# A change to a kernel

A Trainium2 kernel in raw Bass. Each change is traced through the code before it is run; then its result is given, and at the end why.

## The inputs

From the reference program:

~~~python
D_MODEL = 1024
BATCH = 1
SEQ = 512
DEPTH = 1
GRID_W = 64
CTX_LEN = 256
GLA_HEADS = 4
GLA_DK = 64
GLA_DV = 128
GLA_KEY = GLA_HEADS * GLA_DK
GLA_VAL = GLA_HEADS * GLA_DV
GLA_RANK = 16
GLA_CHUNK = 64
GATE_NORMALIZER = 16.0
POOL_WINDOWS = (2, 4, 8, 16)
POOL_GROUPS = 4
POOL_CH = 128
POOL_WIDTH = POOL_GROUPS * POOL_CH
N_BRANCHES = 2
N_EXPERTS = 16
D_EXPERT = 1024
EC_CAPACITY = 2
EPS = 1e-6
CTX_COLS = (GLA_KEY, GLA_VAL, GLA_RANK, GLA_RANK)
N_CTX_COLS = GLA_KEY + GLA_VAL + 2 * GLA_RANK
ALL_COLS = (N_CTX_COLS, GLA_KEY, GLA_VAL, POOL_WIDTH, N_BRANCHES * D_MODEL)
D_IN = N_CTX_COLS + GLA_KEY + GLA_VAL + POOL_WIDTH + N_BRANCHES * D_MODEL
DEPTH_2 = 2
HEAD_DIM = 64
ROPE_THETA = 10000.0
NORM_EPS = 1e-6
QUERY_BLOCK = 128
N_MEM = 256
SWA_HEADS = 8
SWA_KV_HEADS = 2
SWA_WINDOW = 128
NSA_HEADS = 8
NSA_KV_GROUPS = 2
NSA_CMP_BLOCK = 32
NSA_CMP_STRIDE = 16
NSA_SEL_BLOCK = 64
NSA_N_SEL = 16
NSA_WINDOW = 512
NSA_FORCE_BONUS = 1e4
MLA_HEADS = 8
N_BRANCH = 3
def setup_inputs(seed=0):
    out = dict(first_inputs(seed))
    for name, value in second_inputs(seed + 1).items():
        if name != "x":
            out[name + "_2"] = value
    return out
def setup_inputs(seed=0):
    import zlib
    import numpy as np
    out = dict(_drawn_inputs(seed))
    spreads = {}
    factors = {'ctx': 2.72,
     'c_ctx': 3.761,
     'norm1_g': 6.382,
     'norm2_g': 7.023,
     'b_decay': 6.935,
     'gla_norm_g': 8.0,
     'swa_sinks_2': 5.187,
     'nsa_pe_k_2': 8.0,
     'nsa_pe_v_2': 2.712,
     'mla_q_norm_2': 4.65,
     'mla_kv_norm_2': 2.802,
     'norm_xattn_2': 3.425}
    for name, (base, spread) in spreads.items():
        noise = np.random.default_rng([zlib.crc32(name.encode()), seed]).standard_normal(out[name].shape)
        drawn = base * np.exp(spread * noise) if base else spread * noise
        out[name] = jnp.asarray(drawn.astype(out[name].dtype))
    for name, factor in factors.items():
        out[name] = (out[name] * factor).astype(out[name].dtype)
    return out
~~~

## The kernel

This version passes the check below. Parts that the changes do not touch are left out, as marked.

~~~python
from contextlib import ExitStack
import concourse.bass as bass
from concourse import mybir
import numpy as np
F32 = mybir.dt.float32
I32 = mybir.dt.int32
U32 = mybir.dt.uint32
ALU = mybir.AluOpType
ACT = mybir.ActivationFunctionType
AX = mybir.AxisListType
P = 128
T, D, CTX, MEM = 512, 1024, 256, 256
KD, TT = D // P, T // P
# ... lines 14 to 16 left out
E, CAP, FE = 16, 2 * T // 16, 1024
LAYERS = 2
HEADS, HD = 8, 64
# ... lines 20 to 22 left out
NFF = FF // P
# ... lines 24 to 26 left out
SLOT = 8
# ... lines 28 to 35 left out
FF_SLOT = (TILES_LAYER - NFF * 16 - 4 * 48) // SLOT
def slots_of(tiles):
    return -(-tiles // SLOT)
SLOTS_ONE, SLOTS_EXPERT, SLOTS_LAYER = slots_of(TILES_ONE), TILES_EXPERT // SLOT, slots_of(TILES_LAYER)
SLOTS_MEM = TILES_MEM // SLOT
LAYER_AT = [SLOTS_ONE + E * SLOTS_EXPERT, SLOTS_ONE + E * SLOTS_EXPERT + SLOTS_LAYER - SLOTS_MEM]
SLOTS = LAYER_AT[1] + SLOTS_LAYER
MORE = 6
def ring_places():
# ... lines 45 to 48 left out
    place += [order[i % RING] for i in range(SLOTS - LAYER_AT[0])]
    last, before, count, used = {}, [], [], {}
# ... lines 51 to 56 left out
PLACE, BEFORE, LANDINGS = ring_places()
# ... lines 58 to 63 left out
ONE, N_ONE = numbered([
    ("ada", 1), ("adaT", 1), ("pool", 4), ("k", 4), ("r", 2), ("z0", 2), ("q", 2), ("v", 6), ("poolw", 4), ("t0", 2),
    ("z1", 2), ("pm0", 2), ("pm1", 2), ("t1", 2), ("z2", 2), ("pm2", 2), ("pm3", 2), ("t2", 2),
# ... lines 67 to 72 stand in the diff
LATE_AT = [[]] + [LATE[0:4]] + [LATE[4 + 3 * j:7 + 3 * j] for j in range(4)] + [[], []]
LAYS = [numbered([(name, n) for name, n in [
    ("a_fm", 5), ("v", 4),
    ("kcvc", 2), ("b_f0", 2), ("b_f1", 2), ("b_f2", 2),
# ... lines 77 to 80 left out
LAY_SHIFT = [-(LAY_BASE[l] + LAYS[l][0]["b_f2"]) % 3 for l in range(LAYERS)]
# ... lines 82 to 84 left out
LAY_FIXED = {LAYS[0][0]["v"] + 1: 6, LAYS[0][0]["v"] + 2: 7, LAYS[0][0]["v"] + 3: 6, LAYS[0][0]["b_f2"] + 1: 7}
# ... lines 86 to 100 left out
def columns(parts):
    at, n = {}, 0
    for name, width in parts:
        at[name] = (n, width)
        n += width
    return at, n
# ... lines 107 to 128 left out
    add = np.full((TT, P, CB), MASKED / 10, np.float32)
# ... lines 130 to 157 left out
def two_blocks(nc, stream, xT_d, ctxT_d, memT_d, pos_d, cst_d, cs1_d, cse_d, inv_d, pr1_d, pr2_d, out_d):
    ctx = ExitStack()
    with ctx:
# ... lines 161 to 175 left out
        bank = ctx.enter_context(nc.psum_tensor("bank", [P, 8, 512], F32))
# ... lines 177 to 206 left out
        mixT = carve(2048, "p (m t) -> p m t", m=4)
# ... lines 208 to 239 left out
        def slot_tile(p):
            return ring[:, p, :] if p < RING else more[:, p - RING, :]
        where[0] = 0
        cosT, sinT, cosM, sinM = [carve(T) for _ in range(4)]
        pr2 = carve(N_PR2)
        Q = carve(4096, "p (m t) -> p m t", m=8)
# ... lines 246 to 255 left out
        turn1 = carve(T)
        turn2 = carve(T)
        rot = carve(2 * T, "p (b n) -> p b n", b=2)
# ... lines 259 to 298 left out
        hq = h[:, :, :].rearrange("p (u k) (v t) -> p u k v t", u=2, v=2)
# ... lines 300 to 327 left out
        made1, taken1 = sem("made1"), sem("taken1")
        made2, taken2 = sem("made2"), sem("taken2")
# ... lines 330 to 372 left out
        rot_made = sem("rot_made")
# ... lines 374 to 385 left out
        mprod_made, mpart_taken, msnap_made = sem("mprod_made"), sem("mpart_taken"), sem("msnap_made")
        msum_made, mhead_made, mtail_made = sem("msum_made"), sem("mhead_made"), sem("mtail_made")
# ... lines 388 to 390 left out
        class Numbers:
            def __init__(self, first, made_sem, taken_sem, base, shift=0, fixed=None):
                self.first, self.made_sem, self.taken_sem = first, made_sem, taken_sem
                self.base, self.shift, self.fixed = base, shift, fixed or {}
            def no(self, name, t=0):
                return self.first[name] + t
            def bank(self, n):
                return bank[:, self.fixed.get(n, BANK0 + (self.base + n + self.shift) % BANKS), :]
            def wait_made(self, eng, n):
                eng.wait_ge(self.made_sem, self.base + n + 1)
            def wait_taken(self, eng, n):
                eng.wait_ge(self.taken_sem, self.base + n + 1)
# ... lines 403 to 464 left out
        SECTION = [[u for u in UNITS if u["sec"] == s] for s in range(4)]
# ... lines 466 to 468 left out
        def _(sp):
# ... lines 470 to 481 left out
            for s in range(SLOTS):
                if BEFORE[s] is not None:
                    wait_free(BEFORE[s])
                elif s >= RING:
                    sp.wait_ge(made1, ONE["out"] + 1)
                sp.dma_start(slot_tile(PLACE[s]), stream[s]).then_inc(landed[PLACE[s]], 16)
        @block.tensor
        def _(pe):
            class Weights:
# ... lines 491 to 493 left out
                def tile(self, n=1):
                    s = self.pos // SLOT
                    assert (self.pos + n - 1) // SLOT == s
                    if s == self.seen:
                        pe.wait_ge(landed[PLACE[s]], 16 * LANDINGS[s])
                        self.seen += 1
                    a = slot_tile(PLACE[s])[:, (self.pos % SLOT) * P:(self.pos % SLOT + n) * P]
                    self.pos += n
                    return a
                def need(self, s):
                    while self.seen <= s:
                        pe.wait_ge(landed[PLACE[self.seen]], 16 * LANDINGS[self.seen])
                        self.seen += 1
                def done(self):
                    if self.held:
                        return
                    n = self.pos // SLOT - self.back
                    self.back += n
                    self.owed += n
# ... lines 513 to 518 left out
            def mm(out, lhsT, rhs, start, stop, loose=False, free=True):
                ins = pe.matmul(out, lhsT, rhs, start=start, stop=stop, skip_group_check=loose)
                if W.owed and free and not stop:
                    ins.then_inc(slot_read, W.owed)
                    W.owed = 0
                return ins
# ... lines 525 to 528 left out
            def gemm(n, rhs, nk, width=T, m=P, normed=None):
                b = begin(n)
                for k in range(nk):
                    if normed is not None:
                        pe.wait_ge(normed[0], normed[1] + k + 1)
                    ins = mm(b[0:m, 0:width], W.tile(), rhs(k), k == 0, k == nk - 1)
                ins.then_inc(N[0].made_sem, 1)
                W.done()
            def token_part(n, quads, lhs, ks, width):
                for k in ks:
                    ins = mm(N[0].bank(n)[:, 0:width], lhs(k), quads[k][:, 0:width], k == 0, k == len(quads) - 1)
                if ks[-1] == len(quads) - 1:
                    ins.then_inc(N[0].made_sem, 1)
            def gemm_tok(n0, lhs, count, nk, width):
                quads = [W.tile(4) for _ in range(nk)]
                for m in range(count):
                    b = begin(n0 + m)
                    for k in range(nk):
                        ins = mm(b[:, 0:width], lhs(k, m), quads[k][:, 0:width], k == 0, k == nk - 1)
                    ins.then_inc(N[0].made_sem, 1)
                W.done()
            def ms_sum(key, width=T):
# ... lines 551 to 555 left out
                mm(bank[:, MS_BANK, 0:width], c_("ones"), sq[:, 0, 0:width], True, False, free=False)
                pe.wait_ge(squared, sq0 + nk)
                mm(bank[:, MS_BANK, 0:width], c_("ones"), sq[:, 1, 0:width], False, True).then_inc(ms_made, 1)
            def product(b, lhs, rhs, count, first, told, after=None):
                for k in range(count):
                    ins = mm(b[:, 0:H2], lhs(k), rhs(k), first and k == 0, k == count - 1, loose=True)
# ... lines 562 to 567 stand in the diff
                    q = 12 * l + 4 * b + i
                    assert W.pos == s0 * SLOT
                    if l and b == 2 and i == 2:
# ... lines 571 to 573 left out
                    W.need(s0)
                    tiles = lambda f, u: (lambda k: slot_tile(PLACE[s0 + f])[:, P * (4 * u + k):P * (4 * u + k + 1)])
                    otiles = lambda f, u: (lambda k: slot_tile(PLACE[s0 + 2])
# ... lines 577 to 585 stand in the diff
                        pe.wait_ge(mpart_taken, 11 * (q - 1) + 10)
                    product(bank[:, 1, :], sums(1), lambda k: xfold[1][:, k, :], 4, True, mprod_made)
                    product(bank[:, 2, :], sums(0), lambda k: xfold[0][:, k, :], 4, True, mprod_made)
                    if i == 0:
                        pe.wait_ge(o_out, l * 16 + 4 * b + 4)
                    W.need(s0 + 2)
                    product(bank[:, 5, :], otiles(0, 0), lambda k: oq[:, 0, k, 0, :], 2, True, mprod_made)
# ... lines 593 to 595 left out
                    product(bank[:, 3, :], osums(1), lambda k: ofold[:, 1, k, :], 2, True, mprod_made)
                    product(bank[:, 6, :], osums(0), lambda k: ofold[:, 0, k, :], 2, True, mprod_made)
                    pe.wait_ge(msnap_made, 2 * q + 1)
                    product(bank[:, 0, :], tiles(0, 1), lambda k: hq[:, 1, k, 0, :], 4, False, mprod_made)
                    pe.wait_ge(msum_made, 3 * q + 2)
                    pe.wait_ge(mpart_taken, 11 * q + 1)
                    product(bank[:, 1, :], sums(2), lambda k: xfold[2][:, k, :], 4, False, mprod_made)
                    pe.wait_ge(msum_made, 3 * q + 3)
                    W.pos += SLOT
                    W.done()
                    pe.wait_ge(mpart_taken, 11 * q + 2)
                    product(bank[:, 2, :], sums(3), lambda k: hq[:, 1, k, 1, :], 4, False, mprod_made)
                    pe.wait_ge(msnap_made, 2 * q + 2)
                    product(bank[:, 5, :], otiles(0, 1), lambda k: oq[:, 1, k, 0, :], 2, False, mprod_made)
                    pe.wait_ge(mpart_taken, 11 * q + 3)
                    product(bank[:, 3, :], osums(2), lambda k: ofold[:, 2, k, :], 2, False, mprod_made)
                    pe.wait_ge(mpart_taken, 11 * q + 4)
                    product(bank[:, 6, :], osums(3), lambda k: oq[:, 1, k, 1, :], 2, False, mprod_made)
                    pe.wait_ge(mpart_taken, 11 * q + 5)
                    product(bank[:, 1, :], tiles(1, 1), lambda k: xfold[3][:, k, :], 4, False, mprod_made)
                    pe.wait_ge(mpart_taken, 11 * q + 8)
                    product(bank[:, 3, :], otiles(1, 1), lambda k: ofold[:, 3, k, :], 2, False, mprod_made)
                    W.pos += 2 * SLOT
                    W.done()
            def out_round(l, r):
                s0 = LAYER_AT[l] + OUT_SLOT + 4 * r
                q = 2 * l + r
                assert W.pos == s0 * SLOT
                W.need(s0 + 3)
                tiles = lambda f, g, u: (lambda k: slot_tile(PLACE[s0 + 2 * f + g])[:, P * (4 * u + k):P * (4 * u + k + 1)])
# ... lines 626 to 659 left out
            def gate_up_pair(l, p):
                s0 = FF_AT[l] + 4 + 4 * p
# ... lines 662 to 664 left out
                tiles = lambda f, g, u: (lambda k: slot_tile(PLACE[s0 + 2 * f + g])[:, P * (4 * u + k):P * (4 * u + k + 1)])
# ... lines 666 to 694 left out
                for g in range(2):
                    pe.wait_ge(part_taken, 11 * q + 3 + g)
                    product(bank[:, 4 + g, :], sums(3, g), lambda k: hq[:, 1, k, 1, :], 4, False, prod_made)
                for g in range(2):
                    pe.wait_ge(part_taken, 11 * q + 6 + g)
                    product(bank[:, 2 + g, :], tiles(1, g, 1), lambda k: hfold[:, 3, k, :], 4, False, prod_made)
                W.pos += 2 * SLOT
                W.done()
            def down_pair(l, p):
                s0 = FF_AT[l] + 2 * NFF + 6 * p
                q = l * 4 + p
                assert W.pos == s0 * SLOT
                W.need(s0 + 2)
                tiles = lambda half, u: (lambda i: slot_tile(PLACE[s0 + 3 * half + i // 4])
# ... lines 709 to 715 left out
                product(bank[:, 0, :], tiles(0, 0), lambda f: act_q[:, f, 0, 0, :], HF, True, down_made)
# ... lines 717 to 720 left out
                product(bank[:, 1, :], tiles(0, 1), lambda f: act_q[:, f, 1, 0, :], HF, True, down_made)
# ... lines 722 to 724 left out
                W.need(s0 + 5)
                W.pos += 3 * SLOT
                W.done()
                if q:
                    pe.wait_ge(down_taken, 7 * (q - 1) + 7)
                product(bank[:, 2, :], sums(1), fold(1), HF, True, down_made)
                product(bank[:, 3, :], sums(0), fold(0), HF, True, down_made)
                pe.wait_ge(down_taken, 7 * q + 3)
                product(bank[:, 2, :], sums(2), fold(2), HF, False, down_made)
                pe.wait_ge(down_taken, 7 * q + 4)
                product(bank[:, 3, :], sums(3), lambda f: act_q[:, f, 1, 1, :], HF, False, down_made)
                pe.wait_ge(down_taken, 7 * q + 5)
                def read(f):
                    if f % 4 == 3 or f == HF - 1:
# ... lines 739 to 745 stand in the diff
                for j in range(4):
                    ins = mm(b[32 * j:32 * j + 32, :], c2[:, k, :], W.tile(4), k == 0, k == KD - 1, loose=True)
                return ins
            ada_bank = begin(n1("ada"))
            def first_sums(i, width):
                for k in range(KD):
                    pe.wait_ge(x_squared, KD * i + k + 1)
                    mm(bank[:, 3 + i, 0:width], c_("ones"), sq[:, k % 2, 0:width], k == 0, k == KD - 1, free=False
                       ).then_inc(x_summed, 1)
            for k in range(KD):
                ins = ada_step(ada_bank, k)
                if k < KD - 1:
                    W.done()
# ... lines 759 to 761 left out
            ins.then_inc(made1, 1)
            W.done()
# ... lines 764 to 768 left out
            ins.then_inc(made1, 1)
            xh = lambda k: h[:, k, :]
            ch = lambda k: hc[:, k, :]
            for g in range(4):
                gemm(n1("pool", g), xh, KD, normed=(h_made, 0) if g == 0 else None)
            pe.wait_ge(h_made, 2 * KD)
            def gemm2(n):
                ws = [W.tile() for _ in range(KD)]
                for i, (src, w) in enumerate(((xh, T), (ch, CTX))):
                    b = begin(n + i)
                    for k in range(KD):
                        ins = mm(b[:, 0:w], ws[k], src(k), k == 0, k == KD - 1)
                    ins.then_inc(made1, 1)
                W.done()
# ... lines 783 to 786 left out
            def decay_in(d):
                for i, (o, w) in enumerate(((CTX, T), (0, CTX))):
                    b = begin(n1(f"z{d}", i))
                    mm(b[:, 0:w], pr1[:, wuo + P * d:wuo + P * (d + 1)], rbuf[:, o:o + w], True, True
                       ).then_inc(made1, 1)
            def keys_turned(d):
                pe.wait_ge(kd_made, d + 1)
                for i, (a, b_) in enumerate(((0, 4), (4, 6))):
# ... lines 795 to 797 left out
                    ins.then_inc(made1, 1)
            def pool_merge(t):
                gemm(n1(f"pm{t}", 0), xh, KD)
                gemm(n1(f"pm{t}", 1), lambda k: mixT[:, k, :], 4)
            N[0].wait_taken(pe, n1("r", 1))
            decay_in(0)
            gemm(n1("q", 0), xh, KD)
            gemm(n1("q", 1), xh, KD)
            quads = [W.tile(4) for _ in range(KD)]
            for m in range(6):
                b = begin(n1("v", m))
                for k in range(KD):
                    lhs = hc[:, k, P * m:P * m + P] if m < 2 else h[:, k, P * (m - 2):P * (m - 1)]
                    ins = mm(b, lhs, quads[k], k == 0, k == KD - 1)
                ins.then_inc(made1, 1)
            W.done()
            pwo = PR1["poolw"][0]
            for g in range(4):
                b = begin(n1("poolw", g))
                pe.wait_ge(pooled, g + 1)
                mm(b, pr1[:, pwo + P * g:pwo + P * (g + 1)], pT[:, g, :], True, True).then_inc(made1, 1)
            keys_turned(0)
            N[0].wait_taken(pe, n1("poolw", 3))
            for d in range(1, 4):
                decay_in(d)
                pool_merge(2 * d - 2)
# ... lines 824 to 829 stand in the diff
                    c = i if dr == 0 else (3 - i if i < 4 else 15 - i)
                    r = slice(64 * (c % 2), 64 * (c % 2) + 64)
                    for hh in range(4):
                        half = slice(64 * (hh % 2), 64 * (hh % 2) + 64)
                        ins = mm(b[half, P * (hh // 2):P * (hh // 2) + P],
# ... lines 835 to 842 stand in the diff
                hh, m = u // 4, u % 4
                pe.wait_ge(masked, u + 1)
                for dr in range(2):
                    ins = mm(bank[:, hh, P * m:P * (m + 1)], vall[:, 2 + m, P * hh:P * (hh + 1)], pmask[:, u % 2, dr, :],
# ... lines 847 to 849 left out
                for dr in range(2):
                    for c in (2 * m, 2 * m + 1):
                        i = 4 + c if dr == 0 else 11 - c
                        ins = mm(bank[:, hh, CHUNK * c:CHUNK * (c + 1)], SS[r, 2 * dr + hh // 2, i, :],
# ... lines 854 to 857 left out
            def head_sum(hh):
# ... lines 859 to 861 left out
                mm(bank[:, MS_BANK, :], c_("ones"), osq[:, hh, :], True, True).then_inc(o_summed, 1)
            for u in range(17):
                if u < 16:
# ... lines 865 to 867 left out
                    for dr in range(2):
                        d = 2 * dr + hh // 2
                        ins = mm(b[:, P * dr:P * (dr + 1)], km[r, d, P * m:P * (m + 1)], qm[r, d, P * m:P * (m + 1)],
                                 True, True, loose=True)
# ... lines 872 to 878 stand in the diff
            gemm(n1("pm7", 0), xh, KD)
            head_sum(3)
            gemm(n1("pm7", 1), lambda k: mixT[:, k, :], 4)
            for t in range(8):
                for i, k in LATE_AT[t]:
                    ins = ada_step(bank[:, 4 - i, :], k)
                    if k < KD - 1:
                        W.done()
                    else:
                        ins.then_inc(late_made, 1)
                        W.done()
# ... lines 890 to 896 left out
                gemm(n1("merge", 2 * t), xh, KD)
                if t == 0:
                    pe.wait_ge(o_made, 4)
                gemm(n1("merge", 2 * t + 1), lambda k: oT[:, k, :], 4)
            N[0].wait_taken(pe, n1("merge", 15))
            for t in range(8):
                if t == 3:
                    ms_sum(("m", 0), MEM)
                gemm(n1("out", t), lambda k: y[:, k, :], KD)
            ms_sum("rms_2")
            pe.wait_ge(h_made, 3 * KD)
            for j in range(4):
                for k in range(KD):
                    ins = mm(bank[:, j, 0:MEM], W.tile(), mem0[:, k, :], k == 0, k == KD - 1)
                ins.then_inc(kv_made, 1)
                W.done()
            pe.wait_ge(h_made, 4 * KD)
            for m in range(TT):
                for half in range(2):
# ... lines 916 to 918 left out
                    ins.then_inc(made1, 1)
# ... lines 920 to 925 left out
            ins.then_inc(made1, 1)
# ... lines 927 to 930 left out
            ins.then_inc(made1, 1)
# ... lines 932 to 942 left out
            ins.then_inc(made1, 1)
# ... lines 944 to 972 left out
            def square_sum(t):
                pe.wait_ge(both_squared, t + 1)
                mm(bank[:, 0, :], c_("ones"), sq[:, t % 2, :], t == 0, t == KD - 1, free=False).then_inc(both_summed, 1)
            def both(b, lhs, told):
                for k in range(8):
# ... lines 978 to 980 left out
                    ins.then_inc(slot_read if k < 7 else told, 1)
# ... lines 982 to 1017 left out
            for l in range(LAYERS):
                N[0] = Numbers(LAYS[l][0], made2, taken2, LAY_BASE[l], LAY_SHIFT[l], LAY_FIXED)
                no = N[0].no
                ub = l * N_UNITS
                def attend(sec, ready=None, values=None, behind=None):
                    us = SECTION[sec]
                    for s in range(len(us) + 3):
                        if s < len(us):
                            u = us[s]
                            n = ub + u["n"]
                            if ready is not None:
                                ready(s)
                            if n >= 2:
                                pe.wait_ge(exped, n - 1)
                            for side, cols, q, k, start, stop in u["s"]:
                                ins = mm(bank[:, 2 * (n % 2) + side, cols], q, k, start, stop, loose=True)
                            ins.then_inc(scored, 1)
                        if 2 <= s <= len(us) + 1:
                            u = us[s - 2]
                            n = ub + u["n"]
                            pe.wait_ge(scaled, n + 1)
                            if n >= 1:
                                pe.wait_ge(turned_out, n)
                            for side in range(2):
                                for b in range(u["nb"]):
                                    ins = pe.transpose(bank[:, 4 + side, P * b:P * b + P],
                                                       probs[:, n % 3, side, P * b:P * b + P], c_("ident"))
                            ins.then_inc(turned, 1)
                        if s >= 3:
                            u = us[s - 3]
                            n = ub + u["n"]
                            og = l * 16 + u["og"]
                            pe.wait_ge(turned_out, n + 1)
                            if values is not None:
                                values(s - 3)
                            if og >= 2:
                                pe.wait_ge(o_out, og - 1)
                            for part, cols, v, side, block_, start, stop in u["pv"]:
                                ins = mm(bank[part, 6 + og % 2, cols], v, probsT[:, n % 2, side, block_],
                                         start, stop, loose=True)
# ... lines 1058 to 1063 stand in the diff
                    if l and j == 0:
                        ms_sum(("mix", l))
                pe.wait_ge(h_made, hb + KD)
                begin(no("v"))
                v_quads = [W.tile(4) for _ in range(KD)]
                def v_tile(i, ks):
                    m = 3 - i
                    token_part(no("v", i), v_quads, lambda k: h[:, k, P * m:P * m + P], ks, 408)
                def v_behind(s):
# ... lines 1073 to 1079 left out
                    if s == 9:
                        W.done()
# ... lines 1082 to 1086 left out
                attend(0, values=v_values, behind=v_behind)
                merge(l, 0)
                pe.wait_ge(mpart_taken, 11 * (12 * l + 3) + 9)
                gemm(no("kcvc", 0), xh, KD)
                gemm(no("kcvc", 1), xh, KD)
                for j in range(2):
                    gemm(no("b_f0", j), xh, KD)
                b = bank[:, 0, :]
                pe.wait_ge(blocks_made, l + 1)
                for m in range(16):
                    w = W.tile()
                    for i, r in enumerate((slice(0, 64), slice(64, P))):
                        ins = mm(b[r, 0:2 * NCMP], w[:, r], cmpb[i][:, m, :, :], m == 0, m == 15, loose=True)
                ins.then_inc(hid_made, 1)
                W.done()
                for j in range(2):
                    gemm(no("b_f1", j), xh, KD)
                pe.wait_ge(cmp_silu, l + 1)
                for g, r in enumerate((slice(0, 64), slice(64, P))):
                    ins = mm(bank[r, 1, 0:CB], p2("w2k")[0:64, 0:64], cmp_hid[0:64, g, :], True, True, loose=True)
# ... lines 1107 to 1113 left out
                def b_ready(s):
                    if s in (0, 2):
                        N[0].wait_taken(pe, no("b_f1", s // 2))
                    if s == 2:
                        N[0].wait_taken(pe, no("b_f2", 0))
                    if s == 6:
                        N[0].wait_taken(pe, no("b_f2", 1))
# ... lines 1121 to 1181 left out
                if l:
                    pe.wait_ge(h_made, hb + 2 * KD)
                    for j in range(4):
                        gemm(no("xk", j), lambda k: hm[:, k, :], KD, MEM)
# ... lines 1186 to 1188 left out
                for j in range(4):
                    gemm(no("xq", j), lambda k: xg[:, k, :], KD, normed=(xx_made, 8 * l) if j == 0 else None)
# ... lines 1191 to 1195 left out
                attend(3)
                pe.wait_ge(o_out, l * 16 + 16)
                for t in range(8):
                    gemm(no("xo", t), lambda k: OT[:, k, :], 4)
                gemm(no("gu", 0), lambda k: y[:, k, :], KD, normed=(xg_made, l * 16 + KD))
                ms_sum(("f", l))
                gemm(no("gu", 1), lambda k: y[:, k, :], KD)
                gemm(no("gu", 2), xh, KD, normed=(h_made, hb + (1 + l) * KD))
                gemm(no("gu", 3), xh, KD)
# ... lines 1205 to 1208 left out
                W.align(LAYER_AT[1] if l == 0 else SLOTS)
            ms_sum("final")
        @block.scalar
        def _(act):
# ... lines 1213 to 1215 left out
            def norm_squares(key, src, width=T, ready=None, tiles=None):
                i, sq0, add0, nk = NORMS[key]
                for k in range(nk) if tiles is None else tiles:
# ... lines 1219 to 1223 left out
            def norm_root(key, slot_, features, width=T):
                i = NORMS[key][0]
                act.wait_ge(ms_made, i + 1)
                act.activation(rstd[:, slot_, 0:width], bank[:, MS_BANK, 0:width], ACT.Ln, bias=c_("eps"),
                               scale=1.0 / features)
# ... lines 1229 to 1235 stand in the diff
            act.activation(gboth, gboth, ACT.Ln)
            act.drain()
            act.activation(gboth, gboth, ACT.Exp, scale=0.5).then_inc(gain_made, 1)
# ... lines 1239 to 1286 left out
            N.wait_taken(act, n1("pm6", 1))
# ... lines 1288 to 1365 left out
            for l in range(LAYERS):
                N = Numbers(LAYS[l][0], made2, taken2, LAY_BASE[l], LAY_SHIFT[l], LAY_FIXED)
                no = N.no
                ub = l * N_UNITS
                def attend(sec, between=None):
                    us = SECTION[sec]
                    for s in range(len(us) + 3):
                        if s < len(us):
                            u = us[s]
                            n = ub + u["n"]
                            act.wait_ge(biased, n + 1)
                            if u["kind"] == "cmp":
                                p = probs[:, n % 3, :, 0:4 * CB]
                                act.activation(p, p, ACT.Exp).then_inc(exped, 1)
                            else:
                                if n >= 3:
                                    act.wait_ge(turned, n - 2)
                                w = u["nk"] + (u["sink"] is not None)
                                for side in range(2):
                                    ins = act.activation(probs[:, n % 3, side, 0:w], bank[:, 2 * (n % 2) + side, 0:w],
                                                         ACT.Exp, bias=nbias[:, n % 4, side:side + 1],
                                                         accum_out=den[:, n % 4, side:side + 1])
                                ins.then_inc(exped, 1)
                        if 1 <= s <= len(us):
                            u = us[s - 1]
                            n = ub + u["n"]
                            act.wait_ge(turned, n + 1)
                            if n >= 2:
                                act.wait_ge(pv_made, n - 1)
                            act.activation(probsT[:, n % 2, :, 0:P * u["nb"]], bank[:, 4:6, 0:P * u["nb"]], ACT.Copy
                                           ).then_inc(turned_out, 1)
                        if s >= 3 and us[s - 3]["end"]:
                            u = us[s - 3]
                            qt = u["qt"]
                            act.wait_ge(pv_made, ub + u["n"] + 1)
                            act.activation(OT[:, :, P * qt:P * qt + P],
                                           bank[:, 6 + u["og"] % 2, :].rearrange("p (k t) -> p k t", k=4), ACT.Copy
                                           ).then_inc(o_out, 1)
                        if between is not None:
                            between(s)
                if l:
                    act.wait_ge(x_made, l * KD + 1)
# ... lines 1408 to 1414 stand in the diff
                        N.wait_taken(act, no(*ROTATED[at - 2]))
# ... lines 1416 to 1422 stand in the diff
                        for g, made, freed in ((0, 1, 10), (1, 4, 11)):
                            act.wait_ge(mprod_made, 14 * q + made)
                            if q:
                                act.wait_ge(mpart_taken, 11 * (q - 1) + freed)
                            act.activation(first2[:, g, :], bank[:, (0, 5)[g], 0:H2], ACT.Copy).then_inc(msnap_made, 1)
                        act.wait_ge(mprod_made, 14 * q + 7)
                        act.activation(gate4[:, 0:H2], bank[:, 0, 0:H2], ACT.Sigmoid).then_inc(mhead_made, 1)
# ... lines 1430 to 1433 left out
                for j in range(5):
                    rotated("a_fm", j, range(4))
                    if l == 0 and j:
                        norm_squares("rms_f1", lambda k: x[:, k, :], tiles=((0, 1), (2,), (3,), (4, 5, 6, 7))[j - 1])
                attend(0)
# ... lines 1439 to 1447 left out
                for j in range(2):
                    rotated("b_f0", j, range(4))
# ... lines 1450 to 1452 left out
                act.activation(cmp_hid4[64:P, :, :, 0:NCMP], bank[:, 0, :][64:P, 0:2 * NCMP]
                               .rearrange("p (g t c) -> p g t c", g=2, t=1).to_broadcast([64, 2, 4, NCMP]), ACT.Silu)
                act.drain().then_inc(cmp_silu, 1)
# ... lines 1456 to 1462 stand in the diff
                norm_squares(("kv", l), lambda k: lat[:, 3 + k, :], ready=lambda k: N.wait_taken(act, no("lat", 3 + k)))
                norm_root(("kv", l), 1, MLA_C)
                N.wait_taken(act, no("b_f2", 1))
                rotated("kr", 0, (1,))
# ... lines 1467 to 1470 left out
                attend(2)
# ... lines 1472 to 1486 left out
                attend(3)
# ... lines 1488 to 1510 left out
        def _(pool):
# ... lines 1512 to 1515 left out
            for g, w in enumerate(WINDOWS):
                pool.wait_ge(pool_in, g + 1)
                u = pu[g].rearrange("p (r c) -> p r c", r=ROWS)
                src, at, lo = u, 0, 0
                s = 1
                lo, hi = 0, 80
                while s < w:
                    dst = pa[at][:, 0:640].rearrange("p (r c) -> p r c", r=ROWS)
# ... lines 1524 to 1527 left out
                    src, at, s = dst, 1 - at, 2 * s
                base = [pa[i].rearrange("p (r c) -> p r c", c=80)[:, :, 0:64] for i in range(2)]
                if at == 1:
# ... lines 1531 to 1538 left out
                src, at, s, lo, hi = base[0], 1, 1, 0, 24
                while s < w:
                    dst = base[at]
# ... lines 1542 to 1545 left out
                    src, at, s = dst, 1 - at, 2 * s
# ... lines 1547 to 1554 left out
                    if k > 1:
                        pool.wait_ge(added, add0 + k - 1)
                    pool.tensor_tensor(sq[:, 0, 0:width], sq[:, 0, 0:width], sq[:, 1, 0:width], ALU.add
                                       ).then_inc(added, 1)
# ... lines 1559 to 1565 stand in the diff
                dve.tensor_copy(out, N.bank(n)[0:m, 0:width] if src is None else src).then_inc(N.taken_sem, 1)
            def norm(src, dst, gain, slot_, nk, width=T, shift=None, inc=None):
                for k in range(nk):
                    ins = dve.scalar_tensor_tensor(out=dst(k), in0=src(k), scalar=gain(k), in1=rstd[:, slot_, 0:width],
# ... lines 1570 to 1594 left out
            def gain(i, at, c, g):
                dve.scalar_tensor_tensor(out=amp[:, i, :], in0=mods[:, at:at + 8, c], scalar=1.0, in1=p1(g),
# ... lines 1597 to 1599 left out
            modulations(0, N.bank(n1("adaT"))).then_inc(taken1, 1)
# ... lines 1601 to 1615 left out
            for g in range(4):
# ... lines 1617 to 1619 left out
                dve.tensor_copy(pu[g].rearrange("p (r c) -> p r c", r=ROWS)[:, :, 8:72],
                                N.bank(n1("pool", g)).rearrange("p (r c) -> p r c", r=ROWS)).then_inc(taken1, 1)
# ... lines 1622 to 1627 left out
            def chain_a(d):
                if d >= 1:
                    dve.wait_ge(expo_out, d)
                for i, (o, w) in enumerate(((CTX, T), (0, CTX))):
                    n = n1(f"z{d}", i)
                    N.wait_made(dve, n)
                    dve.tensor_scalar(las[:, 0, o:o + w], N.bank(n)[:, 0:w], p1("b_decay", d), None, ALU.add
                                      ).then_inc(taken1, 1)
# ... lines 1636 to 1666 left out
            def take_keys(d):
                for i, (a, b_) in enumerate(((0, 4), (4, 6))):
                    n = n1(f"t{d}", i)
                    N.wait_made(dve, n)
                    dve.tensor_copy(kdT[i][:, 0:b_ - a, d, :],
                                    N.bank(n)[:, 0:P * (b_ - a)].rearrange("p (m c) -> p m c", c=P)
                                    ).then_inc(taken1, 1)
            def pool_merge(t, gate):
                n = n1(f"pm{t}", 1)
                N.wait_made(dve, n)
                dve.wait_ge(gates_made, t + 1)
                dve.tensor_tensor(y[:, t, :], gate, N.bank(n), ALU.mult).then_inc(taken1, 2)
# ... lines 1679 to 1681 left out
            for j in range(2):
                N.wait_made(dve, n1("q", j))
                dve.tensor_scalar(qx[:, j, :], N.bank(n1("q", j)), DKH ** -0.5, None, ALU.mult).then_inc(taken1, 1)
# ... lines 1685 to 1690 left out
            for g in range(4):
                N.wait_made(dve, n1("poolw", g))
                dve.tensor_scalar(mixT[:, g, :], N.bank(n1("poolw", g)), p1("pool_scale", g), None, ALU.mult
                                  ).then_inc(taken1, 1)
# ... lines 1695 to 1705 left out
            for i in range(11):
                for d_ in range(2):
# ... lines 1708 to 1714 left out
                    dr().then_inc(taken1, 1)
# ... lines 1716 to 1725 left out
            for u in range(16):
# ... lines 1727 to 1735 left out
                dr().then_inc(taken1, 1)
# ... lines 1737 to 1767 left out
            for t in range(8):
                n = n1("out", t)
                N.wait_made(dve, n)
                dve.scalar_tensor_tensor(out=x[:, t, :], in0=N.bank(n), scalar=mods[:, 16 + t, 0:1], in1=x[:, t, :],
                                         op0=ALU.mult, op1=ALU.add).then_inc(taken1, 1)
# ... lines 1773 to 1786 left out
            dve.tensor_tensor(aff[:, 0, :, :], lg, stat[:, 0, :].rearrange("p (m o) -> p m o", o=1)
                              .to_broadcast([P, TT, E]), ALU.subtract).then_inc(taken1, 1)
# ... lines 1789 to 1888 left out
            for l in range(LAYERS):
# ... lines 1890 to 1894 left out
                def turned_tile(name, j, out, cos_, sin_, factor=1.0, low=0, raw=None):
                    n = no(name, j)
                    at = ROT[name] + j
                    dve.wait_ge(rot_made, l * N_ROT + at + 1)
# ... lines 1899 to 1905 left out
                    dve.tensor_tensor(out[low:P, :], first[low:P, :], turn2[low:P, :], ALU.add).then_inc(taken2, 1)
                    dr()
                def attend(sec, between=None):
                    us = SECTION[sec]
                    def told(ins):
# ... lines 1911 to 1980 left out
                def slots_landed(s, n):
                    for i in range(s, s + n):
                        dve.wait_ge(landed[PLACE[i]], 16 * LANDINGS[i])
                def fold(out, b11, b12, b21, b22, told):
# ... lines 1985 to 1989 left out
                    dve.tensor_tensor(out(3), b21, out(1), ALU.subtract).then_inc(told, 1)
# ... lines 1991 to 2037 left out
                def merge_pairs(b):
# ... lines 2039 to 2044 left out
                    for i in range(4):
# ... lines 2046 to 2048 left out
                        made = lambda j: dve.wait_ge(mprod_made, 14 * q + j + 1)
# ... lines 2050 to 2077 left out
                        dve.wait_ge(mhead_made, q + 1)
# ... lines 2079 to 2161 left out
                for j in range(5):
                    if j == 1:
                        norm(lambda k: x[:, k, :], lambda k: h[:, k, :], lambda k: mix_gain[:, k:k + 1], 0, KD, inc=h_made)
                    turned_tile("a_fm", j, Q[:, j, :] if j < 4 else K[:, 0, :], cosR, sinR, HD ** -0.5 if j < 4 else 1.0)
# ... lines 2166 to 2171 left out
                attend(0, lambda s: v_taken({1: 1, 5: 2, 10: 3}[s]) if s in (1, 5, 10) else None)
                g0 = l * G_LAYER + 16
# ... lines 2174 to 2180 left out
                dr().then_inc(taken2, 2)
# ... lines 2182 to 2190 left out
                def b_tile(name, j):
                    i = (2 * int(name[-1]) + j + 4) % 6
                    turned_tile(name, j, Q[:, 4 + i, :] if i < 4 else K[:, i - 4, :], cosT, sinT,
                                HD ** -0.5 if i < 4 else 1.0, raw=Q[:, i, :] if i < 4 else None)
                for j in range(2):
                    b_tile("b_f0", j)
                for j in range(2):
                    b_tile("b_f1", j)
                dve.wait_ge(cmp_made, 2 * l + 1)
                dve.tensor_copy(kcmp, bank[:, 1, 0:CB])
                dve.wait_ge(cmp_made, 2 * l + 2)
                for t in range(4):
                    r = slice(CB * t, CB * t + CB)
# ... lines 2204 to 2210 stand in the diff
                wait_root("q")
                norm(lambda k: lat[:, k, :], lambda k: lat[:, k, :], lambda k: p2("qn", k), 0, 3)
                dr().then_inc(lat_normed, 1)
                take(N, no("lat", 4), lat[:, 4, :])
                n = no("kr", 0)
                dve.wait_ge(rot_made, l * N_ROT + ROT["kr"] + 1)
                dve.tensor_tensor(K[0:32, 4, :], N.bank(n)[0:32, :], cosM[0:32, :], ALU.mult)
                dve.tensor_tensor(turn2[0:32, :], rot[0:32, ROT["kr"] % 2, :], sinM[0:32, :], ALU.mult).then_inc(taken2, 1)
                dr()
                dve.tensor_tensor(K[0:32, 4, :], K[0:32, 4, :], turn2[0:32, :], ALU.add)
# ... lines 2221 to 2224 left out
                def mla_take(kind, i):
# ... lines 2226 to 2233 left out
                    if kind == "nope":
                        dve.tensor_scalar(Q[:, i, :], N.bank(n), MLA_D ** -0.5, None, ALU.mult).then_inc(taken2, 1)
                    elif kind == "rope":
                        dve.scalar_tensor_tensor(out=Q[:, 4 + i, :], in0=N.bank(n), scalar=MLA_D ** -0.5, in1=cosM,
                                                 op0=ALU.mult, op1=ALU.mult).then_inc(taken2, 1)
                    else:
                        dve.scalar_tensor_tensor(out=turn2, in0=N.bank(n), scalar=MLA_D ** -0.5, in1=sinM,
                                                 op0=ALU.mult, op1=ALU.mult)
                        dr()
                        dve.tensor_tensor(Q[:, 4 + i, :], Q[:, 4 + i, :], turn2, ALU.add).then_inc(taken2, 1)
# ... lines 2244 to 2252 left out
                attend(2, mla_between)
# ... lines 2254 to 2259 left out
                def residual(name, tell=False, gain_=None):
                    for t in range(8):
                        n = no(name, t)
                        N.wait_made(dve, n)
                        dve.tensor_tensor(x[:, t, :], N.bank(n), x[:, t, :], ALU.add).then_inc(taken2, 1)
# ... lines 2265 to 2274 left out
                for j in range(4):
                    N.wait_made(dve, no("xq", j))
                    dve.scalar_tensor_tensor(out=Q[:, j, :], in0=N.bank(no("xq", j)), scalar=P ** -0.5, in1=rstd[:, 0, :],
                                             op0=ALU.mult, op1=ALU.mult).then_inc(taken2, 1)
# ... lines 2279 to 2287 left out
                dve.wait_ge(gates_made, g0 + 1)
                dve.tensor_tensor(act_ff[:, 0, :], sig[:, 0, :], tmp[:, :], ALU.mult).then_inc(taken2, 2)
# ... lines 2290 to 2308 left out
                def down_sum(p, chunks):
                    s0 = FF_AT[l] + 2 * NFF + 6 * p
# ... lines 2311 to 2335 left out
                dve.wait_ge(gates_made, g0 + 2)
                dve.tensor_tensor(act_ff[:, 1, :], sig[:, 1, :], N.bank(no("gu", 3)), ALU.mult).then_inc(taken2, 2)
# ... lines 2338 to 2384 left out
                for p in range(4):
                    q = 4 * l + p
                    xq = xflat[:, 2 * T * p:2 * T * p + 2 * T].rearrange("p (i t) -> p i t", i=4)
                    def add_product(i, b, part):
                        dr()
                        dve.wait_ge(down_made, 7 * q + i + 1)
                        dve.tensor_tensor(xq[:, part, :], xq[:, part, :], bank[:, b, 0:H2], ALU.add).then_inc(down_taken, 1)
# ... lines 2392 to 2409 left out
ROTATIONS = [("a_fm", 5), ("b_f0", 2), ("b_f1", 2), ("b_f2", 2), ("kr", 1)]
ROT, N_ROT = numbered(ROTATIONS)
ROTATED = [(name, j) for name, n in ROTATIONS for j in range(n)]
G_LAYER = 2
MERGE_SLOT, OUT_SLOT = (9, 31, 54), 66
FF_AT = [LAYER_AT[0] + FF_SLOT - SLOTS_MEM, LAYER_AT[1] + FF_SLOT]
def weight_stream(w):
    stream = np.zeros((SLOTS, P, SLOT * P), np.float32)
    at = [0]
    def put(block, tiles=1):
# ... lines 2420 to 2431 left out
        at[0] = slots * SLOT
# ... lines 2433 to 2448 left out
    def pool_merge(t):
        fm(win, 3104 + P * t)
        fm(w["w_pool_proj"][0], P * t, 4)
# ... lines 2452 to 2600 left out
~~~

## The check

Each version is built for the chip and then run in the instruction-level simulator with its race detector on. The run must end, and the outputs must be finite and agree with the reference within bounds. A version can fail by a data race, a semaphore race, a deadlock, NaN or inf, wrong values, a read of memory that it has not written, or a refusal by the build. The simulator fills memory that was never written with NaN and refuses most reads of bytes that still belong to an earlier tile.

## Change 1, to the kernel above

~~~diff
--- before.py
+++ after.py
@@ -67,6 +67,7 @@
     ("z3", 2), ("pm4", 2), ("pm5", 2), ("t3", 2), ("kv", 12), ("pm6", 2), ("kv_", 10),
     ("s0", 4), ("g0", 1), ("s1", 4), ("g1", 1), ("s2", 4), ("g2", 1), ("s3", 4), ("g3", 1), ("pm7", 2),
     ("merge", 16), ("out", 8), ("h2k", 8), ("logits", 1), ("affT", 1), ("slotT", 1)])
+ONE_FIXED = {ONE["pm6"]: 3, ONE["g0"]: 2}
 def kv_no(i, dr):
     return ONE["kv"] + 2 * i + dr if i < 6 else ONE["kv_"] + 2 * (i - 6) + dr
 LATE = [(i, k) for i in range(2) for k in range(KD)]
@@ -562,6 +563,14 @@
                     if after is not None:
                         after(k)
                 ins.then_inc(told, 1)
+            def merge_head(l, b):
+                s0, q = LAYER_AT[l] + MERGE_SLOT[b], 12 * l + 4 * b
+                assert W.pos == s0 * SLOT
+                W.need(s0)
+                if q:
+                    pe.wait_ge(mhead_made, q)
+                product(bank[:, 0, :], lambda k: slot_tile(PLACE[s0])[:, P * k:P * (k + 1)], lambda k: hq[:, 0, k, 0, :], 4,
+                        True, mprod_made)
             def merge(l, b):
                 for i in range(4):
                     s0 = LAYER_AT[l] + MERGE_SLOT[b] + 3 * i
@@ -577,9 +586,9 @@
                                            [:, P * (4 * f + 2 * u + k):P * (4 * f + 2 * u + k + 1)])
                     sums = lambda j: (lambda k: gate_sums[j][:, P * k:P * k + P])
                     osums = lambda j: (lambda k: branch_sums[j][:, P * k:P * k + P])
-                    if q:
+                    if i:
                         pe.wait_ge(mhead_made, q)
-                    product(bank[:, 0, :], tiles(0, 0), lambda k: hq[:, 0, k, 0, :], 4, True, mprod_made)
+                        product(bank[:, 0, :], tiles(0, 0), lambda k: hq[:, 0, k, 0, :], 4, True, mprod_made)
                     pe.wait_ge(xfold_made, 2 * l + 1 + (b == 2))
                     pe.wait_ge(msum_made, 3 * q + 1)
                     if q:
@@ -739,7 +748,7 @@
                         W.pos += SLOT
                         W.done()
                 product(bank[:, 2, :], tiles(1, 1), fold(3), HF, False, down_made, after=read)
-            N[0] = Numbers(ONE, made1, taken1, 0)
+            N[0] = Numbers(ONE, made1, taken1, 0, 0, ONE_FIXED)
             n1 = N[0].no
             pe.wait_ge(c2_ready, 1)
             def ada_step(b, k):
@@ -824,6 +833,12 @@
                 pool_merge(2 * d - 1)
                 keys_turned(d)
             N[0].wait_taken(pe, n1("t3", 1))
+            def part(n, ks):
+                for k in ks:
+                    ins = mm(N[0].bank(n), W.tile(), xh(k), k == 0, k == KD - 1)
+                if ks[-1] == KD - 1:
+                    ins.then_inc(made1, 1)
+                    W.done()
             for i in range(11):
                 for dr in range(2):
                     b = begin(kv_no(i, dr))
@@ -835,8 +850,9 @@
                                  kdT[c // 8][r, c // 2 % 4, 2 * dr + hh // 2, half],
                                  vall[r, c // 2, P * hh:P * hh + P], True, True, loose=True)
                     ins.then_inc(made1, 1)
+                part(n1("pm6" if i < 6 else "g0", 0), ((0, 1), (2, 3), (4,), (5,), (6,), (7,), (0,), (1,), (2,), (3,), (4,))[i])
                 if i == 5:
-                    pool_merge(6)
+                    gemm(n1("pm6", 1), lambda k: mixT[:, k, :], 4)
             pe.wait_ge(gla_ops, 4)
             pe.wait_ge(state_made, 11)
             def intra(u):
@@ -872,7 +888,9 @@
                     ins.then_inc(made1, 1)
                 if u >= 1:
                     intra(u - 1)
-                if u % 4 == 3:
+                if u in (1, 2, 3):
+                    part(n1("g0"), (4 + u,))
+                elif u % 4 == 3:
                     gemm(n1(f"g{u // 4}"), xh, KD)
                 if u % 4 == 2 and u > 4:
                     head_sum(u // 4 - 1)
@@ -1058,6 +1076,8 @@
                             ins.then_inc(pv_made, 1)
                         if behind is not None:
                             behind(s)
+                        if sec < 3 and s == len(us):
+                            merge_head(l, sec)
                 hb = H_AT[l]
                 for j in range(5):
                     gemm(no("a_fm", j), lambda k: y[:, k, :], KD, normed=(xg_made, l * 16) if j == 0 else None)
@@ -1229,7 +1249,7 @@
                 act.drain()
                 act.activation(rstd[:, slot_, 0:width], rstd[:, slot_, 0:width], ACT.Exp, scale=-0.5
                                ).then_inc(rstd_made, 1)
-            N = Numbers(ONE, made1, taken1, 0)
+            N = Numbers(ONE, made1, taken1, 0, 0, ONE_FIXED)
             n1 = N.no
             act.wait_ge(loaded_pr1, 16)
             act.wait_ge(gain_squared, 1)
@@ -1408,7 +1428,7 @@
                     act.dma_start(pr2, pr2_d[l]).then_inc(loaded_pr2, 16)
                     norm_squares(("mix", l), lambda k: x[:, k, :], ready=lambda k: act.wait_ge(x_made, l * KD + k + 1))
                     norm_root(("mix", l), 0, D)
-                def rotated(name, j, quarters):
+                def rotated(name, j, quarters, told=True):
                     n, at = no(name, j), ROT[name] + j
                     N.wait_made(act, n)
                     if at >= 2:
@@ -1416,7 +1436,8 @@
                     for q in quarters:
                         ins = act.activation(rot[32 * (q ^ 1):32 * (q ^ 1) + 32, at % 2, :],
                                              N.bank(n)[32 * q:32 * q + 32, :], ACT.Copy)
-                    ins.then_inc(rot_made, 1)
+                    if told:
+                        ins.then_inc(rot_made, 1)
                 def merge_gates(b, between=None):
                     for i in range(4):
                         q = 12 * l + 4 * b + i
@@ -1456,7 +1477,7 @@
                 for j in range(2):
                     rotated("b_f1", j, range(4))
                 rotated("b_f2", 0, range(4))
-                attend(1, lambda s: rotated("b_f2", 1, range(4)) if s == 2 else None)
+                attend(1, lambda s: rotated("b_f2", 1, range(2 * s - 4, 2 * s - 2), s == 3) if s in (2, 3) else None)
                 merge_gates(1)
                 norm_squares(("q", l), lambda k: lat[:, k, :], ready=lambda k: N.wait_taken(act, no("lat", k)))
                 norm_root(("q", l), 0, MLA_R)
@@ -1559,7 +1580,7 @@
         @block.vector
         def _(dve):
             dr = dve.drain
-            N = Numbers(ONE, made1, taken1, 0)
+            N = Numbers(ONE, made1, taken1, 0, 0, ONE_FIXED)
             n1 = N.no
             def take(N, n, out, src=None, m=P, width=512):
                 N.wait_made(dve, n)
@@ -2204,7 +2225,21 @@
                     ins = dve.tensor_copy(vcmp[r, t, :], bank[r, 2, 0:P])
                 ins.then_inc(cmp_taken, 1)
                 dve.wait_ge(sgate_made, l + 1)
-                attend(1, lambda s: b_tile("b_f2", s // 3) if s in (0, 3) else None)
+                def b_between(s):
+                    n, i, at = no("b_f2", 1), 3, ROT["b_f2"] + 1
+                    if s == 0:
+                        b_tile("b_f2", 0)
+                    if s == 4:
+                        dve.wait_ge(rot_made, l * N_ROT + at + 1)
+                        dve.tensor_scalar(Q[:, i, :], N.bank(n), HD ** -0.5, None, ALU.mult)
+                        dve.scalar_tensor_tensor(out=turn1, in0=N.bank(n), scalar=HD ** -0.5, in1=cosT,
+                                                 op0=ALU.mult, op1=ALU.mult)
+                    if s == 5:
+                        dve.scalar_tensor_tensor(out=turn2, in0=rot[:, at % 2, :], scalar=HD ** -0.5, in1=sinT,
+                                                 op0=ALU.mult, op1=ALU.mult)
+                        dr()
+                        dve.tensor_tensor(Q[:, 4 + i, :], turn1, turn2, ALU.add).then_inc(taken2, 1)
+                attend(1, b_between)
                 merge_pairs(1)
                 for j in range(4):
                     take(N, no("lat", j), lat[:, j, :])
~~~

### Trace

1. Hunks in order.
- `ONE_FIXED` places pm6(0) in PSUM bank 3 and g0 in bank 2.
- `merge_head` is new: one product into bank 0, telling `mprod_made`. `merge` drops its wait and product for i = 0.
- Three `Numbers(ONE, ...)` calls (tensor, scalar, vector) gain the fixed map.
- `part` spreads pm6(0) and g0 over the kv loop and u = 1..3. `pool_merge(6)` shrinks to pm6(1).
- Tensor `attend` calls `merge_head(l, sec)` at s = len(us), for sec < 3.
- Scalar `rotated` gains `told`; b_f2(1) is split over s = 2 and 3.
- Vector b_f2(1) moves from s = 3 to s = 4 and 5, using turn1, turn2, Q[:,3], Q[:,7] and `taken2`.

2. Does `part` consume weights in stream order? The trips give i=0:(0,1), 1:(2,3), 2:4, 3:5, 4:6, 5:7, so eight pm6 tiles. Then `gemm(n1("pm6", 1), ...)` takes four, which is what `pool_merge(6)` took. At i=6..10, g0 takes k=0..4, and u=1,2,3 give 4+u = 5,6,7. The kv, score and intra products take operands from `kdT`, `vall`, `km`, `qm`, `pmask` and `SS`, not from `W.tile`. The order is unchanged.

3. Do the made1 numbers still match the order of increments? The list has ("kv",12),("pm6",2),("kv_",10). At i=5 both directions increment, then pm6(0) at k=7, then pm6(1). For g0, u=3 increments s0(3), runs intra(2), then `part` increments on k=7. The list has s0 (4), then g0. u=7, 11 and 15 still reach the `elif` with gemm. The counts agree.

4. `part` has no `begin`, so are banks 2 and 3 free? `first_sums` wrote bank 3 (i = 0) at the start, and its reader lies long before pm6 through the h chain: xh itself comes from that norm, and `h_made` was waited. A printed writer of bank 2 before the kv loop is not seen. The bank constants are left out; the banks of the rotation have to be disjoint from `bank[:, hh, ...]`, which intra fills while scores rotate.

Afterwards, intra writes bank hh: hh=2 starts with intra(8) at u=9, and hh=3 later. Is g0's reader done? If `begin` waits for the number BANKS earlier (its body is left out, BANKS is 3 by the `% 3` in LAY_SHIFT), the score of u=7, number g0+4, waits past g0. That closes bank 2, and bank 3 with it, since pm6 is numbered still earlier. All three engines that name these banks got the map.

5. Do open groups clash? pm6(0) and g0 each hold their own bank while other products go elsewhere. The Trainium skill's PSUM page says a `first_mm` clears only its own bank and quadrants, so partial sums in banks 2 and 3 survive. intra in bank 0 at u=1..3 is also apart. Slot release: `W.done()` comes after the last k, and the owed count rides a later non-stop product, hence after the reads on the in-order queue.

6. `merge_head` in bank 0: can scores still be there? At s = len(us) the tensor engine first ran `pe.wait_ge(scaled, n + 1)` for unit len-2. Scores sit in banks `2 * (n % 2) + side`. With an even number of units per section and layer, the last unit uses 2 and 3, and len-2 uses 0 and 1. Its Exp precedes its scaling, because scaling acts on exponentiated probabilities. Section 0 is 4 query tiles by 4 head pairs, 16 units, by the four OT pairs per tile. The unit table is left out, so evenness for section 1 is not visible; an odd count would put live scores into bank 0. The later iterations len+1 and len+2 only transpose (banks 4, 5) and multiply values (6, 7). Nothing overwrites bank 0 before merge.

7. Do the counts in merge hold? The head tells `mprod_made` once, and `merge` at i=0 now skips both wait and product; for i≥1 `if i:` gives the wait and product with q≥1. Scalar waits `14 * q + made` with made=1, met by the early product. Bank 0 gets its `False` continuation only after `msnap_made`. For b=1, q=4: `mhead_made` ≥ 4 is reached by the preceding merge's gates, which scalar finishes before this attend. No cycle appears.

8. Does `assert W.pos == s0 * SLOT` hold early? Before merge 0: a_fm 40 + v 32 = 72 tiles = 9 slots, and MERGE_SLOT[0]=9; v's quads are taken before attend. Before merge 1: kcvc, b_f0, the 16 compressor tiles, b_f1, b_f2 make 80 tiles = 10 slots, and 21+10=31. `b_ready` only waits. For section 2 the lines are left out; `behind(s)` runs before the head, so ordinary interleaving would be finished. `W.need(s0)` depends on slots freed a ring length earlier, not on the latest owed count. `hq` reads h, already covered by the `hb + KD` wait.

9. Scalar split: `range(2 * s - 4, 2 * s - 2)` is (0,1) at s=2 and (2,3) at s=3. `told` is `s == 3`, so `rot_made` rises once, after all four quarters on a strict FIFO engine. Its guard `at - 2` is b_f1(1) for at=10, rot half 0; kr is at=11, half 1. Counting is unbroken.

10. Vector split: i = (4+1+4)%6 = 3, so `Q[:, 3]` raw and `Q[:, 7]` turned, as `b_tile` gave. The bank 7 reads come after `rot_made`, so no overlap with scalar. At s=5 turn2 is written, `dr()` separates both partials from the add, and `taken2` rides the add. The raw write also precedes that drain, so the tensor wait at `if s == 6` covers it. Between s=4 and s=5 a vector attend trip runs; whether it touches turn1 is left out. The missing final `dr()` leaves no printed immediate reader of Q[:,7] on this engine.

11. Could s=4 block? Vector waits for scalar trip 3, which needs biased of unit 3 and the transpose of unit 2. The latter is at tensor trip 4, needing scores of unit 4 and scaled of unit 2. Tensor waits for the scaling of unit s-2 in trip s, before it scores unit s+1, so a scaling lag above two would already lock attention; with lag ≤2, vector trip 4 has scaled unit 2 before `b_between(4)`. At s=5 the scores of unit 5 are needed, issued before tensor's trip-6 wait. No cycle.

12. Does the later bank 7 release collide with values? Value products alternate 6 + og%2, with og = 4 first in section 1 (bank 6), and tensor trip 6 waits for b_f2(1). Trips 3..5 carry units 0..2, which belong to the first group if a group spans at least three units, as four pairs per tile suggest.

13. Weighing: no printed line yields a fault. The riskiest new access is the head product into bank 0 during attend, closed by the `scaled` wait for unit len-2 given an even unit count. Residual doubt rests on hidden unit lists and vector scratch. The forecast is that the version passes.

Verdict before the run: it passes the check (chance of passing: 81 in 100).

### Result

The version passed the check. It also gave the right result on a Trainium2 chip.

## Why change 1 passed

A near version failed with a data race:

~~~text
PsumBankConflict: PSUM bank conflict (core 0): Activation READ(bank) and the earlier DVE READ(bank) both use PSUM bank 7, partitions 0-31, and nothing orders them: the earlier instruction is DVE instruction #716 and engine Activation is only synchronized with DVE instructions through #715.
Prior Instruction I-16302 : DVE TensorScalarPtr wait:S[made2]>=17 out=[dt.float32@arena_set+3917:[[28112, 128], [1, 512]]] in=[dt.float32@bank_set+3584:[[4096, 128], [1, 512]], 0.125] op0=AluOpType.mult reverse0=False op1=AluOpType.bypass reverse1=False apply_transpose=False is_tensor_scalar_addr=False is_scalar_tensor_tensor=False is_tensor_tensor_scan=False negate_second_output=False 
[cut]
~~~

From that version to this one:

~~~diff
--- before.py
+++ after.py
@@ -2230,12 +2230,10 @@
                     if s == 0:
                         b_tile("b_f2", 0)
-                    if s == 2:
-                        N.wait_made(dve, n)
+                    if s == 4:
+                        dve.wait_ge(rot_made, l * N_ROT + at + 1)
                         dve.tensor_scalar(Q[:, i, :], N.bank(n), HD ** -0.5, None, ALU.mult)
-                    if s == 3:
                         dve.scalar_tensor_tensor(out=turn1, in0=N.bank(n), scalar=HD ** -0.5, in1=cosT,
                                                  op0=ALU.mult, op1=ALU.mult)
-                    if s == 4:
-                        dve.wait_ge(rot_made, l * N_ROT + at + 1)
+                    if s == 5:
                         dve.scalar_tensor_tensor(out=turn2, in0=rot[:, at % 2, :], scalar=HD ** -0.5, in1=sinT,
                                                  op0=ALU.mult, op1=ALU.mult)
~~~

The easiest place to break is the split of b_f2(1), whose bank two engines read: the scalar engine's `rotated` copies its four quarters at s = 2 and s = 3, and the vector engine reads the same `N.bank(n)`. `LAY_FIXED` gives `LAYS[0][0]["b_f2"] + 1: 7`, so both use bank 7. Here every vector read of it stands behind `dve.wait_ge(rot_made, l * N_ROT + at + 1)` at s == 4, and `told` is true only at s == 3, so that count follows the last quarter on the scalar engine's strict FIFO.

The near version waited only for `N.wait_made(dve, n)` before its `tensor_scalar`, so nothing ordered the scalar copies at s = 2 against the vector read. The message shows just that: a DVE `TensorScalarPtr` with `wait:S[made2]>=17` and factor 0.125 (HD ** -0.5) reading bank 7, and an Activation read of bank 7, partitions 0-31, unordered. The Activation instruction is cut; it is likely one of the copies in `rotated`. The PSUM page decides that two reads count: any two engines on one bank and quadrant at once collide, reads included.

The trace in hindsight. The forecast was right. Step 10 decided it, naming the `rot_made` wait before the bank 7 reads, with step 9 placing that increment after all four quarters; step 13 nevertheless ranked the head product in bank 0 as the riskiest access.

Step 6 is incomplete, not false, in "Its Exp precedes its scaling, because scaling acts on exponentiated probabilities": for cmp units the Exp itself runs on `probs`, after `act.wait_ge(biased, n + 1)`, so there the bank's reader is not the Exp but an earlier line left out, and the order that the step needs is unharmed.

Steps 4, 6, 8, 10, 11 and 12 rested partly on left-out lines: `begin`, BANKS, the unit table, section 2's weights, the vector `attend`. The pass settles for the simulator, and the chip run by its right result, that these doubts did not break this version.

To carry over. When an operation on a PSUM bank is split so that two engines read it in separate trips, check that one engine's first read waits for the other's last, not merely for the matmul that filled the bank.
